# Delta-rule block inverse: staging of the inverse and merge operands rebuilt on cleared tiles with block-wise DMA instead of mask multiplies

A Trainium2 kernel in Tile, reviewed for correctness before it was run.

## The reference

~~~python
import math
import jax, jax.numpy as jnp
from jax import lax
import numpy as np
D_MODEL = 1024
BATCH = 1
SEQ = 512
DEPTH = 4
DEC_BATCH = 1
DEC_SEQ = 64
PAST_LEN = 256
CHUNK = 64
Q_BLOCK = 128
RMS_EPS = 1e-6
N_MIXERS = 3
N_POOL_LAYERS = (DEPTH + 2) // 3
N_DN_LAYERS = (DEPTH + 1) // 3
N_SB_LAYERS = DEPTH // 3
POOL_WINDOWS = (2, 4, 8, 16)
POOL_GROUPS = len(POOL_WINDOWS)
POOL_GC = D_MODEL // POOL_GROUPS
POOL_BUF = max(POOL_WINDOWS) - 1
DN_HEADS = 8
DN_DK = D_MODEL // DN_HEADS
DN_DV = D_MODEL // DN_HEADS
DN_KW = DN_HEADS * DN_DK
DN_VW = DN_HEADS * DN_DV
DN_QKV = 2 * DN_KW + DN_VW
DN_CONV = 4
SB_HEADS = 16
SB_DH = D_MODEL // SB_HEADS
D_FF = ((8 * D_MODEL // 3 + 127) // 128) * 128
FFN_CONV = 3
kernel_name = "hybrid_pool_gdn_stickbreak_stream_step"
def _rmsnorm(x, g):
    xf = x.astype(jnp.float32)
    y = xf * lax.rsqrt(jnp.mean(xf * xf, axis=-1, keepdims=True) + RMS_EPS)
    return (y * g.astype(jnp.float32)).astype(x.dtype)
def _l2norm(x):
    xf = x.astype(jnp.float32)
    return xf * lax.rsqrt(jnp.sum(xf * xf, axis=-1, keepdims=True) + RMS_EPS)
def _causal_dwconv(x, buf, w):
    width = w.shape[0]
    L = x.shape[1]
    xp = jnp.concatenate([buf.astype(x.dtype), x], axis=1)
    y = xp[:, 0:L] * w[0]
    for i in range(1, width):
        y = y + xp[:, i:i + L] * w[i]
    return y, xp[:, xp.shape[1] - (width - 1):]
def _pool_mixer(h, buf, w, scale, start):
    B, L, D = h.shape
    ext = jnp.concatenate([buf.astype(h.dtype), h], axis=1).astype(jnp.float32)
    cs = jnp.concatenate([jnp.zeros((B, 1, D), jnp.float32), jnp.cumsum(ext, axis=1)], axis=1)
    n_avail = (start + jnp.arange(L) + 1).astype(jnp.float32)
    hi = cs[:, POOL_BUF + 1:]
    means = []
    for g, win in enumerate(POOL_WINDOWS):
        sl = slice(g * POOL_GC, (g + 1) * POOL_GC)
        lo = cs[:, POOL_BUF + 1 - win:POOL_BUF + 1 - win + L, sl]
        cnt = jnp.minimum(n_avail, float(win))
        means.append((hi[..., sl] - lo) / cnt[None, :, None])
    d = jnp.concatenate(means, axis=-1) - ext[:, POOL_BUF:]
    y = jnp.einsum('blgc,gce->blge', d.reshape(B, L, POOL_GROUPS, POOL_GC), w.astype(jnp.float32))
    y = y.reshape(B, L, D) * scale.astype(jnp.float32)
    return y.astype(h.dtype), ext[:, ext.shape[1] - POOL_BUF:].astype(buf.dtype)
def _gated_delta_chunked(q, k, v, beta, g, s0, chunk):
    B, L, H, DK = q.shape
    DV = v.shape[-1]
    n = L // chunk
    def blk(t):
        t = t.reshape((B, n, chunk, H) + t.shape[3:])
        return jnp.moveaxis(jnp.swapaxes(t, 2, 3), 1, 0)
    q, k, v, beta, g = blk(q), blk(k), blk(v), blk(beta), blk(g)
    gc = jnp.cumsum(g, axis=-1)
    idx = jnp.arange(chunk)
    lower_incl = idx[:, None] >= idx[None, :]
    lower_strict = idx[:, None] > idx[None, :]
    diff = gc[..., :, None] - gc[..., None, :]
    decay_incl = jnp.exp(jnp.where(lower_incl, diff, -jnp.inf))
    decay_strict = jnp.where(lower_strict, decay_incl, 0.0)
    kb = k * beta[..., None]
    m = jnp.einsum('nbhid,nbhjd->nbhij', kb, k) * decay_strict
    eye = jnp.eye(chunk, dtype=jnp.float32)
    rhs = jnp.concatenate([v * beta[..., None], kb * jnp.exp(gc)[..., None]], axis=-1)
    sol = lax.linalg.triangular_solve(eye + m, rhs, left_side=True, lower=True, unit_diagonal=True)
    u, w = sol[..., :DV], sol[..., DV:]
    attn = jnp.einsum('nbhid,nbhjd->nbhij', q, k) * decay_incl
    qg = q * jnp.exp(gc)[..., None]
    kg = k * jnp.exp(gc[..., -1:] - gc)[..., None]
    glast = jnp.exp(gc[..., -1])
    def step(s, xs):
        u_c, w_c, qg_c, kg_c, attn_c, gl_c = xs
        v_new = u_c - jnp.einsum('bhck,bhkv->bhcv', w_c, s)
        o_c = jnp.einsum('bhck,bhkv->bhcv', qg_c, s) + jnp.einsum('bhij,bhjv->bhiv', attn_c, v_new)
        s = s * gl_c[..., None, None] + jnp.einsum('bhck,bhcv->bhkv', kg_c, v_new)
        return s, o_c
    s_fin, o = lax.scan(step, s0, (u, w, qg, kg, attn, glast))
    o = jnp.swapaxes(jnp.moveaxis(o, 0, 1), 2, 3).reshape(B, L, H, DV)
    return o, s_fin
def _gated_delta_mixer(h, conv_buf, s0, w_in, conv_w, a_log, dt_bias, norm_w, w_out, chunk):
    B, L, _ = h.shape
    proj = h @ w_in
    qkv, z, a, b = jnp.split(proj, [DN_QKV, DN_QKV + DN_VW, DN_QKV + DN_VW + DN_HEADS], axis=-1)
    qkv, new_conv = _causal_dwconv(qkv, conv_buf, conv_w)
    qkv = jax.nn.silu(qkv)
    q, k, v = jnp.split(qkv, [DN_KW, 2 * DN_KW], axis=-1)
    q = _l2norm(q.reshape(B, L, DN_HEADS, DN_DK)) * (DN_DK ** -0.5)
    k = _l2norm(k.reshape(B, L, DN_HEADS, DN_DK))
    v = v.reshape(B, L, DN_HEADS, DN_DV).astype(jnp.float32)
    beta = jax.nn.sigmoid(b.astype(jnp.float32))
    g = -jnp.exp(a_log.astype(jnp.float32)) * jax.nn.softplus(a.astype(jnp.float32) + dt_bias.astype(jnp.float32))
    o, s_new = _gated_delta_chunked(q, k, v, beta, g, s0.astype(jnp.float32), chunk)
    o = _rmsnorm(o, norm_w) * jax.nn.silu(z.reshape(B, L, DN_HEADS, DN_DV).astype(jnp.float32))
    y = o.reshape(B, L, DN_VW).astype(h.dtype) @ w_out
    return y, new_conv, s_new.astype(s0.dtype)
def _sb_attend(q, k, v, q_pos, k_pos):
    z = jnp.einsum('bqhd,bshd->bhqs', q, k).astype(jnp.float32) * (SB_DH ** -0.5)
    mask = k_pos[None, :] < q_pos[:, None]
    log_1m = jnp.where(mask, jax.nn.log_sigmoid(-z), 0.0)
    rest = lax.cumsum(log_1m, axis=3, reverse=True) - log_1m
    a = jnp.where(mask, jnp.exp(jax.nn.log_sigmoid(z) + rest), 0.0)
    return jnp.einsum('bhqs,bshd->bqhd', a, v.astype(jnp.float32))
def _sb_mixer(h, k_past, v_past, w_qkv, w_out, start):
    B, L, _ = h.shape
    q, k, v = jnp.split(h @ w_qkv, 3, axis=-1)
    q = q.reshape(B, L, SB_HEADS, SB_DH)
    k = k.reshape(B, L, SB_HEADS, SB_DH)
    v = v.reshape(B, L, SB_HEADS, SB_DH)
    if k_past is None:
        nq = L // Q_BLOCK
        qb = jnp.moveaxis(q.reshape(B, nq, Q_BLOCK, SB_HEADS, SB_DH), 1, 0)
        pb = jnp.arange(L).reshape(nq, Q_BLOCK)
        k_pos = jnp.arange(L)
        o = lax.map(lambda qp: _sb_attend(qp[0], k, v, qp[1], k_pos), (qb, pb))
        o = jnp.moveaxis(o, 0, 1).reshape(B, L, SB_HEADS, SB_DH)
    else:
        k_all = jnp.concatenate([k_past.astype(k.dtype), k], axis=1)
        v_all = jnp.concatenate([v_past.astype(v.dtype), v], axis=1)
        o = _sb_attend(q, k_all, v_all, start + jnp.arange(L), jnp.arange(k_all.shape[1]))
    y = o.reshape(B, L, SB_HEADS * SB_DH).astype(h.dtype) @ w_out
    return y, k, v
def _conv_ffn(h, buf, w_up, conv_w, conv_b, w_down):
    val, gate = jnp.split(h @ w_up, 2, axis=-1)
    gate, new_buf = _causal_dwconv(gate, buf, conv_w)
    return (jax.nn.silu(gate + conv_b) * val) @ w_down, new_buf
def _trunk(x, pool_bufs, dn_conv_bufs, dn_states, sb_k_past, sb_v_past, ffn_bufs, start, dn_chunk, p):
    n_pool, n_dnc, n_dn, n_k, n_v, n_ffn = [], [], [], [], [], []
    for i in range(DEPTH):
        kind, j = i % N_MIXERS, i // N_MIXERS
        h = _rmsnorm(x, p['mix_norm'][i])
        if kind == 0:
            y, buf = _pool_mixer(h, pool_bufs[j], p['pool_w'][j], p['pool_scale'][j], start)
            n_pool.append(buf)
        elif kind == 1:
            y, cbuf, s = _gated_delta_mixer(h, dn_conv_bufs[j], dn_states[j], p['dn_w_in'][j], p['dn_conv_w'][j],
                                            p['dn_a_log'][j], p['dn_dt_bias'][j], p['dn_norm'][j],
                                            p['dn_w_out'][j], dn_chunk)
            n_dnc.append(cbuf)
            n_dn.append(s)
        else:
            kp = None if sb_k_past is None else sb_k_past[j]
            vp = None if sb_v_past is None else sb_v_past[j]
            y, kn, vn = _sb_mixer(h, kp, vp, p['sb_w_qkv'][j], p['sb_w_out'][j], start)
            n_k.append(kn)
            n_v.append(vn)
        x = x + y
        h = _rmsnorm(x, p['ffn_norm'][i])
        y, fbuf = _conv_ffn(h, ffn_bufs[i], p['ffn_w_up'][i], p['ffn_conv_w'][i], p['ffn_conv_b'][i],
                            p['ffn_w_down'][i])
        n_ffn.append(fbuf)
        x = x + y
    y = _rmsnorm(x, p['final_norm'])
    return (y, jnp.stack(n_pool), jnp.stack(n_dnc), jnp.stack(n_dn), jnp.stack(n_k), jnp.stack(n_v),
            jnp.stack(n_ffn))
def setup_inputs(seed: int = 0) -> dict:
    key = jax.random.key(seed)
    ks = list(jax.random.split(key, 32))
    f32 = jnp.float32
    def nrm(k, shape, fan_in):
        return jax.random.normal(k, shape, f32) * (fan_in ** -0.5)
    def gain(k, shape):
        return 1.0 + 0.02 * jax.random.normal(k, shape, f32)
    dt = jnp.exp(jax.random.uniform(ks[20], (N_DN_LAYERS, DN_HEADS), f32, math.log(1e-3), math.log(1e-1)))
    return {
        "x_prompt": jax.random.normal(ks[0], (BATCH, SEQ, D_MODEL), f32),
        "x_sample": jax.random.normal(ks[1], (DEC_BATCH, DEC_SEQ, D_MODEL), f32),
        "state_pool": jax.random.normal(ks[2], (N_POOL_LAYERS, DEC_BATCH, POOL_BUF, D_MODEL), f32),
        "state_dn_conv": jax.random.normal(ks[3], (N_DN_LAYERS, DEC_BATCH, DN_CONV - 1, DN_QKV), f32),
        "state_dn": 0.1 * jax.random.normal(ks[4], (N_DN_LAYERS, DEC_BATCH, DN_HEADS, DN_DK, DN_DV), f32),
        "cache_sb_k": jax.random.normal(ks[5], (N_SB_LAYERS, DEC_BATCH, PAST_LEN, SB_HEADS, SB_DH), f32),
        "cache_sb_v": jax.random.normal(ks[6], (N_SB_LAYERS, DEC_BATCH, PAST_LEN, SB_HEADS, SB_DH), f32),
        "state_ffn_conv": jax.random.normal(ks[7], (DEPTH, DEC_BATCH, FFN_CONV - 1, D_FF), f32),
        "mix_norm": gain(ks[8], (DEPTH, D_MODEL)),
        "ffn_norm": gain(ks[9], (DEPTH, D_MODEL)),
        "final_norm": gain(ks[10], (D_MODEL,)),
        "pool_w": nrm(ks[11], (N_POOL_LAYERS, POOL_GROUPS, POOL_GC, POOL_GC), POOL_GC),
        "pool_scale": gain(ks[12], (N_POOL_LAYERS, D_MODEL)),
        "dn_w_in": nrm(ks[13], (N_DN_LAYERS, D_MODEL, DN_QKV + DN_VW + 2 * DN_HEADS), D_MODEL),
        "dn_conv_w": nrm(ks[14], (N_DN_LAYERS, DN_CONV, DN_QKV), DN_CONV),
        "dn_a_log": jnp.log(jax.random.uniform(ks[15], (N_DN_LAYERS, DN_HEADS), f32, 1.0, 16.0)),
        "dn_dt_bias": jnp.log(jnp.expm1(dt)),
        "dn_norm": gain(ks[16], (N_DN_LAYERS, DN_DV)),
        "dn_w_out": nrm(ks[17], (N_DN_LAYERS, DN_VW, D_MODEL), DN_VW),
        "sb_w_qkv": nrm(ks[18], (N_SB_LAYERS, D_MODEL, 3 * SB_HEADS * SB_DH), D_MODEL),
        "sb_w_out": nrm(ks[19], (N_SB_LAYERS, SB_HEADS * SB_DH, D_MODEL), SB_HEADS * SB_DH),
        "ffn_w_up": nrm(ks[21], (DEPTH, D_MODEL, 2 * D_FF), D_MODEL),
        "ffn_conv_w": nrm(ks[22], (DEPTH, FFN_CONV, D_FF), FFN_CONV),
        "ffn_conv_b": 0.01 * jax.random.normal(ks[23], (DEPTH, D_FF), f32),
        "ffn_w_down": nrm(ks[24], (DEPTH, D_FF, D_MODEL), D_FF),
    }
def reference(x_prompt, x_sample, state_pool, state_dn_conv, state_dn, cache_sb_k, cache_sb_v, state_ffn_conv,
              mix_norm, ffn_norm, final_norm, pool_w, pool_scale, dn_w_in, dn_conv_w, dn_a_log, dn_dt_bias,
              dn_norm, dn_w_out, sb_w_qkv, sb_w_out, ffn_w_up, ffn_conv_w, ffn_conv_b, ffn_w_down):
    p = dict(mix_norm=mix_norm, ffn_norm=ffn_norm, final_norm=final_norm, pool_w=pool_w, pool_scale=pool_scale,
             dn_w_in=dn_w_in, dn_conv_w=dn_conv_w, dn_a_log=dn_a_log, dn_dt_bias=dn_dt_bias, dn_norm=dn_norm,
             dn_w_out=dn_w_out, sb_w_qkv=sb_w_qkv, sb_w_out=sb_w_out, ffn_w_up=ffn_w_up, ffn_conv_w=ffn_conv_w,
             ffn_conv_b=ffn_conv_b, ffn_w_down=ffn_w_down)
    bp = x_prompt.shape[0]
    dtp = x_prompt.dtype
    zero_pool = jnp.zeros((N_POOL_LAYERS, bp, POOL_BUF, D_MODEL), dtp)
    zero_dnc = jnp.zeros((N_DN_LAYERS, bp, DN_CONV - 1, DN_QKV), dtp)
    zero_dn = jnp.zeros((N_DN_LAYERS, bp, DN_HEADS, DN_DK, DN_DV), state_dn.dtype)
    zero_ffn = jnp.zeros((DEPTH, bp, FFN_CONV - 1, D_FF), dtp)
    y_prompt, pool_p, dnc_p, dn_p, k_p, v_p, ffn_p = _trunk(
        x_prompt, zero_pool, zero_dnc, zero_dn, None, None, zero_ffn, 0, CHUNK, p)
    y_sample, pool_s, dnc_s, dn_s, k_s, v_s, ffn_s = _trunk(
        x_sample, state_pool, state_dn_conv, state_dn, cache_sb_k, cache_sb_v, state_ffn_conv,
        PAST_LEN, x_sample.shape[1], p)
    return (y_prompt, y_sample, pool_p, pool_s, dnc_p, dnc_s, dn_p, dn_s, k_p, k_s, v_p, v_s, ffn_p, ffn_s)
_drawn_inputs = setup_inputs
def setup_inputs(seed=0):
    import zlib
    import numpy as np
    out = dict(_drawn_inputs(seed))
    spreads = {}
    factors = {'final_norm': 8.531,
     'pool_scale': 2.677,
     'dn_norm': 19.631,
     'ffn_conv_b': 6.908,
     'cache_sb_k': 6.245,
     'cache_sb_v': 2.753}
    for name, (base, spread) in spreads.items():
        noise = np.random.default_rng([zlib.crc32(name.encode()), seed]).standard_normal(out[name].shape)
        drawn = base * np.exp(spread * noise) if base else spread * noise
        out[name] = __import__('jax').numpy.asarray(drawn.astype(out[name].dtype))
    for name, factor in factors.items():
        out[name] = (out[name] * factor).astype(out[name].dtype)
    return out
~~~

## The kernel before

This version passed the check below.

Parts that the change does not touch are left out, as marked.

~~~python
from collections import Counter, defaultdict
import heapq
from contextlib import ExitStack
import numpy as np
import concourse.bass as bass
import concourse.tile as tile
from concourse import mybir
F32 = mybir.dt.float32
F32R = mybir.dt.float32r
BF16 = mybir.dt.bfloat16
AF = mybir.ActivationFunctionType
ALU = mybir.AluOpType
PSUM = bass.MemoryType.PSUM
class Eng:
    def __init__(self, flow, name, obj):
        self.flow, self.name, self.obj = flow, name, obj
    def __getattr__(self, op):
        f = getattr(self.obj, op)
        def call(*a, **k):
            self.flow.charge(self.name, op, a, k)
            r = f(*a, **k)
            self.flow.log(r, op)
            if self.name in self.flow.ORDERED:
                prev = self.flow.prev.get(self.name)
                if prev:
                    self.flow.tc.add_manual_dep(r.ins, prev, mybir.DependencyInfo(mybir.DependencyClass.NoSync, mybir.DependencyReason.DATA), reason="keep_in_program_order")
# ... lines 27 to 29 left out
class Flow:
    LAT = 140.0
    LATS = {("PE", "A"): 197, ("PE", "V"): 197, ("PE", "PE"): 0, ("A", "A"): 143, ("A", "V"): 142, ("A", "G"): 200, ("A", "PE"): 260,
            ("V", "V"): 127, ("V", "A"): 128, ("V", "G"): 160, ("V", "PE"): 240, ("G", "G"): 102, ("G", "V"): 80, ("G", "A"): 80, ("G", "PE"): 195}
    INF = float("inf")
    TABLES = {"Exp": ("Exp", "Tanh"), "Tanh": ("Exp", "Tanh"), "Ln": ("Ln",), "Silu": ("Silu",)}
    ORDERED = ("PE", "V", "A", "G", "S")
# ... lines 37 to 71 left out
    def when(self, ap, eng=None):
# ... lines 73 to 76 left out
        L = self.LATS
# ... lines 78 to 119 left out
    def charge(self, eng, op, a, k):
# ... lines 121 to 150 left out
        w[:] = [x for x in w if not (lo <= x[0] and x[1] <= hi)]
        w.append((lo, hi, end, eng))
        for x in args:
            m = x.tensor.name
            self.la[m] = max(self.la[m], end + self.LAT)
    def log(self, r, op): pass
    def slots(self, tag, n):
        self.bufs[tag] = n
        self.rel[tag] = [0.0] * n
    def took(self, t, tag, cls=None):
        n = t.tensor.name
        assert self.live[tag] < self.bufs[tag], tag
        self.live[tag] += 1
        self.tag[n] = (tag, cls)
        if cls:
            self.cls[cls] += 1
        self.la[n] = heapq.heappop(self.rel[tag])
    def free(self, *ts):
        for t in ts:
            n = t.tensor.name
            tag, cls = self.tag.pop(n)
            self.live[tag] -= 1
            if cls:
                self.cls[cls] -= 1
            heapq.heappush(self.rel[tag], self.la[n])
    def spawn(self, gen, prio):
        self.seq += 1
        t = [prio, self.seq, gen, ()]
        self.tasks.append(t)
        return t
    def fire(self, name):
        self.ev[name] = True
    def ready(self, cond):
        r = 0.0
        for c in cond:
# ... lines 186 to 190 left out
            elif isinstance(c, tuple):
                tag, n = c[0], c[1]
                cls = c[2] if len(c) > 2 else None
                if self.live[tag] + n > self.bufs[tag] or (cls and self.cls[cls] + n > self.lim[cls]):
                    x = self.INF
                else:
# ... lines 197 to 226 left out
D=1024; KD=8; NT=576; HW=288; DFF=2816; NF=22
HALF=((0,288),(288,576))
XW=592
TN={'mat': 2,
# ... lines 231 to 233 left out
 'rec': 2,
 'cv': 6,
 'M': 2,
 'tu': 4,
 'tu_': 2,
 'mg': 3,
 'U': 2,
 'v': 2,
# ... lines 242 to 252 left out
 'w': 4,
 'order': 'k0 q0 q1 k1 k2 q2 k3 q3 v2 v0 v1 v3 k4 q4 k5 k6 q6 k7 q5 q7 z1 z0 z2 z3 v5 v4 v6 v7 z4 z5 z7 z6',
 'pa': 3,
 'pb': 2,
# ... lines 257 to 269 left out
SPV=1140.0
class Step:
    def __init__(self, ctx, tc, I, O):
# ... lines 273 to 275 left out
        self.cp=ctx.enter_context(tc.tile_pool(name="const",bufs=1))
        self.sp=ctx.enter_context(tc.tile_pool(name="sb",bufs=1))
        self.dp=ctx.enter_context(tc.tile_pool(name="dr",bufs=1,space=bass.MemoryType.DRAM))
        self.pp=ctx.enter_context(tc.tile_pool(name="ps",bufs=1,space=PSUM))
# ... lines 280 to 284 left out
    def _t(self,shape,dt,tag,cls=None):
        self.n+=1
        t=self.sp.tile(shape,dt,tag=tag,name=f"{tag}_{self.n}",bufs=self.f.bufs[tag])
        self.f.took(t,tag,cls)
        return t
    def a(self,dt=F32,cls=None): return self._t([128,608],dt,"a",cls)
    def b(self,dt=F32): return self._t([128,1160],dt,"b")
    def r(self): return self._t([128,1024],F32,"r")
    def q(self,dt=F32): return self._t([128,304],dt,"q")
    def d(self,cls): return self._t([128,128],F32,"d",cls)
    def s(self,shape,dt,tag,bufs):
        if tag not in self.f.bufs: self.f.slots(tag,bufs)
        return self._t(shape,dt,tag)
    def p(self,cls="c"):
        self.n+=1
        t=self.pp.tile([128,512],F32,tag="p",name=f"p{self.n}",bufs=8)
        self.f.took(t,"p",cls)
        return t
    def c(self,shape,dt,name): return self.cp.tile(shape,dt,tag=name,name=name)
    def dram(self,shape):
        self.n+=1
        return self.dp.tile(shape,F32,tag=f"d{self.n}",name=f"d{self.n}")
    def loader(self):
        for i,(src,nk,w) in enumerate(self.specs):
# ... lines 309 to 311 left out
            self.S.dma_start(out=v,in_=src)
            self.spl.append(self.f.spawn(self.splitter(raw,nk,w),40 if i>1 else 3))
            if i<2: self.f.fire(f"ld{i+2}")
            else: self.f.cur[0]=30
    def splitter(self,raw,nk,w):
# ... lines 317 to 321 left out
        self.A.activation(hl[:,0,:n],raw[:,:n],AF.Copy)
        self.wq.append((hl,nk,w))
        self.f.fire("w%d"%i)
        yield [hl]
# ... lines 326 to 343 left out
    def job(self,gen,*specs):
        self.specs+=specs
        self.jobs.append(gen)
    def gemm(self,P,w,c0,x,nk,halves=(0,1),need=None,spans=HALF,n=128,ks=None):
        mm=self.E.matmul
        for i in ks or range(nk):
# ... lines 350 to 354 left out
            s=i==0; e=i==nk-1
            wh,wl=w[:,0,i,c0:c0+n],w[:,1,i,c0:c0+n]
            for h in halves:
                a,b=spans[h]
                mm(P[h][:n,:b-a],wh,xh[:,a:b],start=s,stop=False)
                mm(P[h][:n,:b-a],wh,xl[:,a:b],start=False,stop=False)
            for h in halves:
                a,b=spans[h]
                mm(P[h][:n,:b-a],wl,xh[:,a:b],start=False,stop=e)
    def setup(self):
        nc=self.nc; I=self.I; V=self.V; S=self.S
        self.ident=self.c([128,128],F32,"c_ident")
        self.ones=self.c([128,128],F32,"ones"); V.memset(self.ones,1.0)
        self.one=self.ones[:,0:1]
        self.zero=self.c([128,1],BF16,"zero"); V.memset(self.zero,0.0)
        self.xh=[self.c([128,XW],F32R,f"xh{m}") for m in range(KD)]; self.xl=[self.c([128,XW],F32R,f"xl{m}") for m in range(KD)]
        self.gc=self.c([128,88],F32,"gains")
        self.lnexp(); self.rt=self.c([128,5],F32,"rt"); self.mh=self.c([128,5],F32,"mh"); V.memset(self.mh,-0.5)
        self.fc=[(self.c([128,88],F32,"fcw%d"%l),self.c([128,44],F32,"fst%d"%l)) for l in range(4)]
        self.idb=self.c([128,128],BF16,"idb")
    def setup2(self):
        I=self.I; V=self.V; S=self.S; later="x1"
        def load(name,prio):
            t=self.c([128,128],F32,name)
            def g():
                yield [later]
                S.dma_start(out=t,in_=I[name])
            self.f.spawn(g(),prio)
            return t
        for l in range(4):
            self.f.spawn(self.cols(self.fc[l][0],[(I["ffn_conv_w"][l].rearrange("i (j p) -> (i j) p",p=128),0,66),
                (I["ffn_conv_b"][l].rearrange("(j p) -> j p",p=128),66,22)],later),60+l)
            self.f.spawn(self.cols(self.fc[l][1],[(I["state_ffn_conv"][l,0].rearrange("i (j p) -> (i j) p",p=128),0,44)],later),60+l)
        self.m64=load("c_m64",72); self.m128=load("c_m128",72); self.mblk=load("c_mblk",72)
        def bf(name,shape,dt=BF16):
            t=self.c(shape,dt,name+"b")
            def g():
                yield [later]
                yield [("q",1)]
                r=self.q()
                S.dma_start(out=r[:,:shape[1]],in_=I[name])
                yield [r]
                V.tensor_copy(t,r[:,:shape[1]])
                self.f.free(r)
            self.f.spawn(g(),70)
            return t
        self.mpos=bf("c_dnpos",[128,128]); self.mneg=bf("c_dnneg",[128,128]); self.mkb=bf("c_sbmask",[128,192])
        self.ntri=bf("c_negtri",[128,128],F32R); self.none=self.c([128,128],F32R,"none")
        def g():
            yield [later]
            V.tensor_copy(self.idb,self.ident)
            V.tensor_scalar(out=self.none,in0=self.ones,scalar1=-1.0,scalar2=None,op0=ALU.mult)
        self.f.spawn(g(),71)
    def gains(self):
        I=self.I
        self.f.spawn(self.cols(self.gc[:,32:88],[(I["ffn_norm"].rearrange("l (m p) -> (l m) p",p=128),0,32),
            (I["final_norm"].rearrange("(m p) -> m p",p=128),32,8),
            (I["pool_scale"].rearrange("l (m p) -> (l m) p",p=128),40,16)],"pst"),6)
        yield from self.cols(self.gc[:,0:32],[(I["mix_norm"].rearrange("l (m p) -> (l m) p",p=128),0,32)],ev="gains")
    def cols(self,dst,parts,after=None,ev=None):
        n=sum(p[2] for p in parts)
        if after: yield [after]
        yield [("q",1)]
        r=self.q()
# ... lines 419 to 490 left out
    def rsqrt(self,out,s,scale):
        V,A=self.V,self.A; n=s.shape[1]
# ... lines 493 to 532 left out
    def outproj(self,W,o,st,nst,gbase,xin=None):
        specs=[(W[:,:,128*m:128*m+128],KD,128) for m in range(KD)]
        def gen():
            def part(w,P,ks): yield from self.gemm(P,w,0,lambda i:(o[i][:,0],o[i][:,1]),KD,need=lambda i,h:f"{st}:o{i}",ks=ks)
            for ms in ((0,1),(2,),(3,),(4,),(5,),(6,),(7,)):
                W=[]; P=[]
                for m in ms:
                    W.append((yield from self.wget()))
                    yield [("p",2,"g")]
                    P.append((self.p("g"),self.p("g")))
                    yield from part(W[-1][0],P[-1],range(KD-len(ms)+1))
                for i,m in enumerate(ms):
# ... lines 545 to 551 left out
    def ffn(self,l,st,nst,gnext):
        I=self.I; V,A,G=self.V,self.A,self.G
# ... lines 554 to 601 left out
        def up(j,stag):
            def gen():
# ... lines 604 to 609 left out
                if stag:
                    W=[]
                    for i in (0,1): W.append((yield from self.wget()))
                    P=[[None,None],[None,None]]; ps[j,0],ps[j,1]=P
                    for h in (0,1):
# ... lines 615 to 620 left out
                else:
                    for i in (0,1):
                        w,hl=yield from self.wget()
                        yield [("p",2,"g")]
                        P=[self.p("g"),self.p("g")]; ps[j,i]=P
# ... lines 626 to 629 left out
        def down(js,last):
# ... lines 631 to 633 left out
            def fin():
                for j in js: self.f.free(act.pop(j))
            def both():
                for mp in range(4):
                    w,hl=yield from self.wget()
                    for mi in (0,1):
                        m=2*mp+mi
                        yield [("p",2,"g")]
                        P=[self.p("g"),self.p("g")]
# ... lines 643 to 647 left out
            def stag():
                W={}
# ... lines 650 to 654 left out
                for h,m in seq[:4]:
                    if m%2==0: W[m//2]=yield from self.wget()
                    yield [("p",1,"g")]
                    P4.append([None,None]); P4[m][h]=self.p("g")
                    yield from part(P4[m],h,m,range(n-1))
                for i,(h,m) in enumerate(seq):
                    if i<4:
                        P=P4[i]
                        yield from part(P,h,m,(n-1,))
                    else:
                        if h==0 and m%2==0: W[m//2]=yield from self.wget()
                        yield [("p",1,"g")]
                        P=[None,None]; P[h]=self.p("g")
# ... lines 668 to 693 left out
    def start(self,st,gbase):
        I=self.I; V,A,G=self.V,self.A,self.G; f=self.f
        for m in range(KD): self.x[m]=self.a()
        ssq=self.ssq=self.c([128,2,5],F32,"ssq"); V.memset(ssq,1.0)
        R=[None]*5; left=[2]*5
# ... lines 699 to 728 left out
        PC=((0,256),(256,576)); part={1:0,4:1}; done=Counter()
        def load():
            for tb in range(5):
                n=128 if tb<4 else 64
# ... lines 733 to 758 left out
    def final(self,st):
        O=self.O; V,A,G=self.V,self.A,self.G; f=self.f
# ... lines 761 to 803 left out
    def pool(self,l,j,st,nst,gnext,after=None):
        I=self.I; O=self.O; V,A,G,S=self.V,self.A,self.G,self.S; mm=self.E.matmul; f=self.f
        PB=15; rt=self.rt
# ... lines 807 to 889 left out
        def run():
            w=[]
            for b in range(5):
# ... lines 893 to 895 left out
                for q in (0,1):
                    if b==0: w.append((yield from self.wget()))
                    yield [("p",1,"g")]
                    p=self.p("g")
# ... lines 900 to 913 left out
        def band(m,h):
            g=m//2; q=m//4
            yield [f"{st}:band"]+[f"{st}:y{b}:{q}" for b in ((0,1,2),(2,3,4))[h]]
            B=Bd[0][:,223*g:223*g+223]
# ... lines 918 to 920 left out
            p=self.p()
            mm(p[:,0:288],self.zero[:,0:1].to_broadcast([128,128]),self.zero[:,0:1].to_broadcast([128,288]),start=True,stop=False)
            if h==0:
                mm(p[:,0:143],yv[0],B[:,:143],start=False,stop=False)
# ... lines 925 to 942 left out
    def dn(self,l,st,nst,gnext):
        nc=self.nc; I=self.I; O=self.O; mm=self.E.matmul; T_=self.E.transpose; V=self.V; A=self.A; G=self.G; S=self.S; f=self.f
        W=I["dn_w_in"][0].rearrange("(k p) f -> p k f",p=128)
        SO=515
# ... lines 947 to 953 left out
        gh=[None]
        cc=[slice(128*c,128*c+128) for c in range(4)]; sm=slice(512,576); ss=slice(SO,SO+64)
        blocks=[(128*b,128*b+128) for b in range(4)]+[(512,576)]
        def prep():
# ... lines 958 to 971 left out
        def ab_post(P):
# ... lines 973 to 977 left out
            Y=Yt[:40,:NT]; t=t_[:40,:NT]; F=Ft[:,:NT]
# ... lines 979 to 1023 left out
        def ab_w():
# ... lines 1025 to 1035 left out
            f.free(rw)
            abw.append((w,hl)); f.fire(f"{st}:abw")
        f.spawn(ab_w(),20)
        def first(post):
# ... lines 1040 to 1054 left out
        def bank(h,mask,p,q,qo):
            sel=idr[:,h:h+1].to_broadcast([128,128])
            for t_,o,src,n in ((p,0,slice(0,512),512),(q,qo,sm,64)):
                mm(t_[:,o:o+n],sel,gh[0][:,src],start=True,stop=mask is None)
                if mask is not None:
# ... lines 1060 to 1062 left out
        def sums(sq,o):
            yield [sq[:,:o+64],("p",1)]
            q=self.p()
            for b in range(4): mm(q[:,b:b+1],sq[:,cc[b]],self.ones[:,0:1],start=True,stop=True)
            for r in (0,64): mm(q[r:r+64,4:5],sq[:,o:o+64],self.ones[:,0:1],start=True,stop=True)
            yield [q[:,:5]]
            return q
        def conv(t,P,d=None):
            rb=self.rb[st]
            yield [("a",2,"cv")]
            C=self.a(cls="cv"); c=self.a(cls="cv")
            G.memset(C[:,0:3],0.0); G.tensor_copy(C[:,515:518],cst_[:,t::24])
# ... lines 1075 to 1091 left out
            return c,C
        kq={}; Mt={}; dM={}; TU={}; Uf={}; vb={}; oo={}; dno={}
        def proj(t,post,prio):
            def gen():
                w,hl=yield from self.wget()
                yield [("p",2,"g")]
                P=[self.p("g"),self.p("g")]
# ... lines 1099 to 1125 left out
        def mat(h):
            k=kq[h][:,0]
            yield [k[:,:579],("a",1,"M"),("p",2),("t",1)]
            M=self.a(cls="M"); r=self.s([128,5],F32,"t",8)
            p=self.p(); q=self.p()
            G.memset(r,1.0)
            for c in range(4): mm(p[:,cc[c]],k[:,cc[c]],k[:,cc[c]],start=True,stop=True)
            mm(q[:64,:64],k[:,ss],k[:,ss],start=True,stop=True)
            yield [p,q[:64,:64],r,"@V"]
            for c in range(4): V.scalar_tensor_tensor(out=M[:,cc[c]],in0=p[:,cc[c]],scalar=1.0,in1=self.ident,op0=ALU.mult,op1=ALU.mult,accum_out=r[:,c:c+1])
            V.scalar_tensor_tensor(out=M[:64,sm],in0=q[:64,:64],scalar=1.0,in1=self.ident[:64,:64],op0=ALU.mult,op1=ALU.mult,accum_out=r[:64,4:5])
            V.tensor_scalar(out=r,in0=r,scalar1=4e-6,scalar2=None,op0=ALU.add)
            V.reciprocal(out=rk2[:,h],in_=r)
            G.tensor_tensor(out=r,in0=r,in1=mhalf,op=ALU.pow)
            yield [f"{st}:dec",("p",1)]
            p2=self.p()
            G.memset(M[64:128,sm],0.0)
            bank(h,self.mpos,p2,q,64)
            yield [r,rk2[:,h]]
# ... lines 1145 to 1148 left out
            yield [p2,q[:64,64:128],"@A"]
            for c in range(4): A.activation(M[:,cc[c]],p2[:,cc[c]],AF.Exp,scale=-1.0,bias=bE[:,c,h:h+1])
            A.activation(M[:64,sm],q[:64,64:128],AF.Exp,scale=-1.0,bias=bE[:64,4,h:h+1])
            f.free(p2)
            yield [M[:,:NT],"@V"]
            for c in range(4): V.scalar_tensor_tensor(out=M[:,cc[c]],in0=p[:,cc[c]],scalar=rk2[:,h,c:c+1],in1=M[:,cc[c]],op0=ALU.mult,op1=ALU.mult)
            V.scalar_tensor_tensor(out=M[:64,sm],in0=q[:64,:64],scalar=rk2[:64,h,4:5],in1=M[:64,sm],op0=ALU.mult,op1=ALU.mult)
            f.free(p,q)
            g=h//4; o=18*(h%4)
            if g not in dM: dM[g]=self.dram([72,32,32])
            d=dM[g]
            yield [M[:,:NT]]
            for b in range(4):
                S.dma_start(out=d[o:o+16].rearrange("(c b) i j -> b i c j",b=4)[b],
                    in_=M[32*b:32*b+32,:512].rearrange("p (c j) -> p c j",j=128)[:,:,32*b:32*b+32])
            for b in range(2): S.dma_start(out=d[o+16+b],in_=M[32*b:32*b+32,512+32*b:544+32*b])
            Mt[h]=self.dram([128,NT]); S.dma_start(out=Mt[h],in_=M[:,:NT])
            f.free(M)
            f.fire(f"{st}:M{h}")
        def inverse(g):
            yield [f"{st}:M{h}" for h in range(4*g,4*g+4)]
            yield [("h",1),("q",1)]
            hl=self._t([128,2,1024],F32,"h")
            if g: f.lim["w"]=4
            v3=lambda t: t.rearrange("p (i j) -> p i j",j=32)
            Bt,Tt=hl[:,0],hl[:,1]; MB,T=v3(Bt),v3(Tt)
            S.dma_start(out=MB[:72],in_=dM[g])
            G.memset(Tt[:72],0.0); G.memset(Tt[:72,0:1024:33],1.0)
            prt=self.q()
            yield [Bt,Tt]
            for j in range(31):
                yield ["@G"]
                n=31-j; w=j+1
                pr=prt[:72,:n*w].rearrange("p (a b) -> p a b",b=w)
                G.tensor_tensor(out=pr,in0=MB[:72,j+1:,j:j+1].to_broadcast([72,n,w]),in1=T[:72,j:j+1,:w].to_broadcast([72,n,w]),op=ALU.mult)
                G.tensor_tensor(out=T[:72,j+1:,:w],in0=T[:72,j+1:,:w],in1=pr,op=ALU.subtract)
            f.free(prt)
            yield [Tt,"@A"]
            A.activation(MB[:72],T[:72].rearrange("p i j -> p j i"),AF.Copy)
            r=[]
            for X,Xt in ((T,Tt),(MB,Bt)):
                d=self.dram([72,32,32])
                yield [Xt,("a",1,"tu"),("d",1,"tu_")]
                S.dma_start(out=d,in_=X[:72])
                c=self.a(cls="tu"); cs=self.d("tu_")
                cv=c[:,:512].rearrange("p (h c j) -> p h c j",h=4,c=4)
                for h in range(4): S.dma_start(out=cv[:,h],in_=d[18*h:18*h+16].rearrange("(c b) i j -> (b i) c j",b=4))
                S.dma_start(out=cs[:64].rearrange("p (h j) -> p h j",j=32),in_=d.rearrange("(h q) i j -> h q i j",q=18)[:,16:18].rearrange("h b i j -> (b i) h j"))
                r.append((c,cs))
            f.free(hl)
            TU[g]=r
            f.fire(f"{st}:inv{g}")
        def bc(m): return m.rearrange("p (a m) -> p a m",a=1).to_broadcast([128,4,128])
        def v4(t): return t[:,:512].rearrange("p (a m) -> p a m",m=128)
        def b32(t): return t.rearrange("p (b j) -> p b j",j=32)
        def merge(h):
            g=h//4; hh=h%4
            yield [f"{st}:inv{g}",("a",3,"mg"),("a",1,"U")]
            M=self.a(cls="mg"); S.dma_start(out=M[:,:NT],in_=Mt.pop(h))
            T=self.a(cls="mg"); U=self.a(cls="U"); P=self.a(cls="mg")
            (Tc,Ts),(Uc,Us)=TU[g]
            yield [Tc,Uc,Ts,Us,M,"@G"]
            G.tensor_tensor(out=v4(P),in0=v4(M),in1=bc(self.m64),op=ALU.mult)
            G.tensor_tensor(out=P[:64,sm],in0=M[:64,sm],in1=self.m64[:64,:64],op=ALU.mult)
            for X,Xc,Xs in ((U,Uc,Us),(T,Tc,Ts)):
                for c in range(4):
                    G.tensor_tensor(out=b32(X[:,cc[c]]),in0=Xc[:,128*hh+32*c:128*hh+32*c+32].rearrange("p (a j) -> p a j",a=1).to_broadcast([128,4,32]),in1=b32(self.mblk),op=ALU.mult)
                G.tensor_tensor(out=b32(X[:64,sm]),in0=Xs[:64,32*hh:32*hh+32].rearrange("p (a j) -> p a j",a=1).to_broadcast([64,2,32]),in1=b32(self.mblk[:64,:64]),op=ALU.mult)
            if hh==3: f.free(Tc,Ts,Uc,Us)
            yield [P,U,("p",2)]
            G.tensor_tensor(out=v4(M),in0=v4(M),in1=bc(self.m128),op=ALU.mult)
            p=self.p(); q=self.p()
            for c in cc: mm(p[:,c],P[:,c],U[:,c],start=True,stop=True)
            mm(q[:64,:64],P[:64,sm],U[:64,sm],start=True,stop=True)
            yield [p,q,"@A"]
            A.activation(P[:,:512],p,AF.Copy)
            A.activation(P[:64,sm],q[:64,:64],AF.Copy)
            yield [P,T]
            for c in cc: mm(p[:,c],T[:,c],P[:,c],start=True,stop=True)
            mm(q[:64,:64],T[:64,sm],P[:64,sm],start=True,stop=True)
            yield [p,q,"@V"]
            V.tensor_tensor(out=U[:64,sm],in0=U[:64,sm],in1=q[:64,:64],op=ALU.subtract)
            V.tensor_tensor(out=U[:,:512],in0=U[:,:512],in1=p,op=ALU.subtract)
            for c in cc: mm(q[:,c],P[:,c],T[:,c],start=True,stop=True)
            yield [q,"@V"]
            V.tensor_tensor(out=T[:,:512],in0=T[:,:512],in1=q,op=ALU.subtract)
            f.free(q)
            yield [U,M]
            for c in cc: mm(p[:,c],M[:,c],U[:,c],start=True,stop=True)
            yield [p,"@A"]
            A.activation(P[:,:512],p,AF.Copy)
            yield [P,T]
            for c in cc: mm(p[:,c],T[:,c],P[:,c],start=True,stop=True)
            yield [p,"@V"]
            V.tensor_tensor(out=U[:,:512],in0=U[:,:512],in1=p,op=ALU.subtract)
            f.free(p,T,P,M)
            Uf[h]=U
            f.fire(f"{st}:U{h}")
        def v_post(h):
            def g(P):
                c,_=yield from conv(16+h,P)
                yield [c[:,:579],("a",1,"v"),("d",1,"vs"),("p",2)]
                t=self.a(cls="v"); ts=self.d("vs")[:64]
                p=self.p(); q=self.p()
                for b in range(4): T_(p[:,cc[b]],c[:,cc[b]],self.ident)
                T_(q[:64,:128],c[:,ss],self.ident)
                yield [p,q,"@A"]
                yield [f"{st}:kn{h}"]
                for b in range(4): A.activation(t[:,cc[b]],p[:,cc[b]],AF.Copy,scale=vsc[:,h,b:b+1])
                A.activation(ts,q[:64,:128],AF.Copy,scale=vsc[:64,h,4:5])
                f.free(p,q,c)
# ... lines 1260 to 1263 left out
        def prep_rec(h):
# ... lines 1265 to 1267 left out
            yield [("a",2,"pr"),("a",1,"eg"),("p",2),("d",1,"ks"),("t",1)]
            at=self.a(cls="pr"); eg=self.a(cls="eg"); kg=self.a(cls="pr"); kgs=self.d("ks")[:64]; gl=self.s([128,5],F32,"t",8)
            p=self.p(); q=self.p()
            bank(h,self.mneg,p,q,0)
            yield [p,q,"@A"]
            for c in range(4): A.activation(at[:,cc[c]],p[:,cc[c]],AF.Exp,bias=ngc[:,c,h:h+1])
            A.activation(at[:64,sm],q[:64,:64],AF.Exp,bias=ngc[:64,4,h:h+1])
            yield [at]
            for c in cc: mm(p[:,c],k[:,c],q_[:,c],start=True,stop=True)
            mm(q[:64,:64],k[:,ss],q_[:,ss],start=True,stop=True)
            yield [p,q,"@V"]
            V.tensor_tensor(out=at[:,:512],in0=p,in1=at[:,:512],op=ALU.mult)
            V.tensor_tensor(out=at[:64,sm],in0=q[:64,:64],in1=at[:64,sm],op=ALU.mult)
            yield [at]
            bank(h,None,p,q,0)
            yield [p,q,"@A"]
            A.activation(eg[:,:512],p,AF.Exp)
            A.activation(eg[:,sm],q[:,:64],AF.Exp)
            yield [eg]
            for b in range(4): T_(p[:,cc[b]],k[:,cc[b]],self.ident)
            T_(q[:64,:128],k[:,ss],self.ident)
            G.tensor_copy(gl[:,0:4],eg[:,127:512:128]); G.tensor_copy(gl[:,4:5],eg[:,575:576])
            G.tensor_tensor(out=q_[:,:512],in0=q_[:,:512],in1=eg[:,:512],op=ALU.mult)
            G.tensor_tensor(out=q_[:,ss],in0=q_[:,ss],in1=eg[:,sm],op=ALU.mult)
            f.free(eg)
            yield [p,q,"@A"]
            for b in range(4): A.activation(kg[:,cc[b]],p[:,cc[b]],AF.Copy,scale=ekg[:,b,h:h+1])
            A.activation(kgs,q[:64,:128],AF.Copy,scale=ekg[:64,4,h:h+1])
            f.free(p,q)
            pre[h]=(at,kg,kgs,gl)
            f.fire(f"{st}:pre{h}")
        def rec(h):
            if h: yield [f"{st}:r{h-1}x"]
            yield [f"{st}:pre{h}",f"{st}:U{h}",f"{st}:v{h}"]
            t=kq.pop(h); k=t[:,0]; q_=t[:,1]; U=Uf.pop(h); vt,vs=vb.pop(h); at,kg,kgs,gl=pre.pop(h)
            yield [("p",1,"o"),("a",1,"o_"),("d",1,"S")]
            op=self.p("o"); o=self.a(cls="o_")
            s=self.d("S")
            S.dma_start(out=s,in_=I["state_dn"][0,0,h])
            for c in (4,0,1,2,3):
                if c<4: n=128; ks=k[:,cc[c]]; qs=q_[:,cc[c]]; us=U[:,cc[c]]; as_=at[:,cc[c]]; od=op[:,cc[c]]; vv=vt[:,cc[c]]; kk=kg[:,cc[c]]
                else: n=64; ks=k[:,ss]; qs=q_[:,ss]; us=U[:64,sm]; as_=at[:64,sm]; od=op[:,:64]; vv=vs; kk=kgs
                if c==0: s=None
                if s is not None:
# ... lines 1312 to 1344 left out
                if c==4:
                    S.dma_start(out=O["dn_s"][0,0,h],in_=s); f.free(s)
                    yield [op[:,:64],"@A"]
                    A.activation(o[:,sm],op[:,:64],AF.Copy)
                if c==1: f.fire(f"{st}:r{h}x")
            f.free(U,vt,vs,at,kg,kgs,gl,t)
# ... lines 1351 to 1354 left out
            yield [o,("a",1,"eg"),"@A"]
            sq=self.a(cls="eg")
            A.activation(sq[:,:NT],o[:,:NT],AF.Square)
            q=yield from sums(sq,512)
# ... lines 1359 to 1364 left out
            p=self.p()
            for i in range(4): mm(p[:,cc[i]],r[:,i:i+1].to_broadcast([128,128]),self.ident,start=True,stop=True)
            mm(q[:,128:192],r[:,4:5].to_broadcast([128,128]),self.ident[:,0:64],start=True,stop=True)
            f.free(r)
            yield [p,q[:,128:192],"@V"]
            V.scalar_tensor_tensor(out=o[:,:512],in0=p,scalar=nw,in1=o[:,:512],op0=ALU.mult,op1=ALU.mult)
            V.scalar_tensor_tensor(out=o[:,sm],in0=q[:,128:192],scalar=nw,in1=o[:,sm],op0=ALU.mult,op1=ALU.mult)
            f.free(p,q)
            oo[h]=o
            f.fire(f"{st}:on{h}")
        def z_post(h):
            def g(P):
                rb=self.rb[st]
                yield [("a",2,"cv")]
                z=self.a(cls="cv"); y=self.a(cls="cv")
                yield [P[0],P[1],"@V"]
                for i in (0,1):
# ... lines 1382 to 1389 left out
                yield [f"{st}:on{h}"]
                o=oo.pop(h)
                yield [o,z,"@V"]
                V.tensor_tensor(out=z[:,:NT],in0=o[:,:NT],in1=z[:,:NT],op=ALU.mult)
# ... lines 1394 to 1402 left out
            return g
        f.lim.update({k:TN[k] for k in ('cv','M','tu','tu_','mg','U','v','vs','pr','eg','ks','o_','S','rr')})
        def k_(h):
            if h: proj(8+h,qk_post(h,0),TN['pk'])
# ... lines 1407 to 1438 left out
    def sb(self,l,st,nst,gnext):
        I=self.I; O=self.O; f=self.f; V,A,G,S=self.V,self.A,self.G,self.S; mm=self.E.matmul; T_=self.E.transpose
        W=I["sb_w_qkv"][0].rearrange("(k p) f -> p k f",p=128)
# ... lines 1442 to 1456 left out
        EE={}; vt={}; pv={}; pk={}; qT={}; kT={}; kP={}; oo={}
# ... lines 1458 to 1464 left out
        def v_ev(q,b,p):
            yield [f"{st}:rt"]
            yield [p[:,:256],"@A"]
            v,v4=vt[q]
            A.activation(v4[:,:256] if b==4 else v[:,256*b:256*b+256],p[:,:256],AF.Copy,scale=rt[:,b:b+1])
            f.free(p)
            c0=256*q
            if b==3: S.dma_start(out=O["v_p"][0,0].rearrange("(b p) h d -> p b (h d)",p=128)[:,:,c0:c0+256],in_=v[:,:1024].rearrange("p (b c) -> p b c",c=256))
            if b==4:
                S.dma_start(out=O["v_s"][0,0].rearrange("p h d -> p (h d)")[:,c0:c0+256],in_=v4[64:128,:256])
                f.fire(f"{st}:v{q}")
        def values(q):
            def gen():
                self.spg=TN['SPG2']
                w=[]
                for i in (0,1): w.append((yield from self.wget()))
                yield [("b",1),("q",1)]
                vt[q]=(self.b(),self.q())
# ... lines 1483 to 1497 left out
        HS=(slice(0,64),slice(64,128))
# ... lines 1499 to 1562 left out
        def proj(which,p_):
            def gen():
                w,hl=yield from self.wget()
                yield [("p",2,"g")]
                P=[self.p("g"),self.p("g")]
# ... lines 1568 to 1574 left out
        def attend(p_,e):
# ... lines 1576 to 1631 left out
            for i in order:
# ... lines 1633 to 1635 left out
                if i==2:
                    ps+=[(z[2][:,256+64*b:320+64*b],kp[:,256*e+128*b:256*e+128*b+128],slice(512,576)) for b in (0,1)]
                    ps.append((z[2][:,384:448],k_[e][:,448:576],slice(512,576)))
                sc(*ps)
                for b in ((0,),(1,3),(2,))[i]: diag(b)
# ... lines 1641 to 1668 left out
        def av(p_):
            yield [f"{st}:E{p_}:0",f"{st}:E{p_}:1",f"{st}:v{p_//2}",f"{st}:past{p_//2}"]
            v,v4=vt[p_//2]; pt=pv[p_//2]
            E=[EE.pop((p_,e)) for e in (0,1)]
            yield [v,v4[:,:256],pt,("p",2)]+[E[e][i][:,:wid[i]] for e in (0,1) for i in range(3)]
            op=self.p(); os_=self.p()
            h=[(slice(64*e,64*e+64),128*(p_%2)+64*e) for e in (0,1)]
            for b in (0,1):
                for e,(hs,c0) in enumerate(h): mm(os_[hs,0:64],pt[:,256*b+c0:256*b+c0+64],E[e][2][:,256+64*b:320+64*b],start=b==0,stop=False)
            for e,(hs,c0) in enumerate(h): mm(os_[hs,0:64],v4[:,c0:c0+64],E[e][2][:,384:448],start=False,stop=True)
            for b in (0,1,2,3):
                i,c,n=reg[b]
                for e,(hs,c0) in enumerate(h): mm(op[hs,128*b:512],v[:,256*b+c0:256*b+c0+64],E[e][i][:,c:c+n],start=b==0,stop=b==3)
            f.free(*E[0].values(),*E[1].values())
            if p_%2: f.free(v,v4,pt)
            yield [("b",1)]
            t=oo[p_]=self.b(F32R).rearrange("p (l n) -> p l n",l=2)
# ... lines 1686 to 1707 left out
    def run(self,A="P0 F0 D1 F1 S2 F2 P3 F3 E"):
        A=A.split()
        self.setup()
        gb=lambda s: None if s=="E" else (32 if s[0]=="F" else 0)+8*int(s[1])
        self.start(A[0],gb(A[0]))
        for st,nst in zip(A,A[1:]):
            l=int(st[1]); g=gb(nst)
            if st[0]=="P": self.pool(l,l//3,st,nst,g,after="P0:done" if l else None)
            if st[0]=="F": self.ffn(l,st,nst,g)
            if st[0]=="D": self.dn(l,st,nst,g)
            if st[0]=="S": self.sb(l,st,nst,g)
        self.final(A[-1])
        self.f.spawn(self.loader(),1)
        self.f.spawn(self.worker(),100)
        self.setup2()
        self.f.run()
def consts():
    c={}
    c["c_ident"]=np.eye(128,dtype=np.float32)
    B=np.zeros((128,4,223),np.float32)
    s,t=np.arange(128)[:,None],np.arange(143)[None,:]
    for g in range(4):
        w=2<<g
        B[:,g,:143]=((t>=s)&(t-s<w))/w-(t==s)
        B[:,g,143:159]=((t>=s)&(t-s<w))[:,:16]*(1/np.minimum(np.arange(16)+1,w)-1/w)
        u=np.concatenate([np.arange(64),np.arange(-15,0)])[:,None]; v=np.arange(64)[None,:]
        B[:79,g,159:]=((v>=u)&(v-u<w))/w-(v==u)
    c["c_band"]=B.reshape(128,892)
    i=np.arange(128); I_,J_=i[:,None],i[None,:]
    c["c_dnpos"]=np.where(J_>=I_,1e30,0).astype(np.float32)
    c["c_dnneg"]=np.where(J_<I_,-1e30,0).astype(np.float32)
    c["c_m64"]=((I_//64==J_//64)&(I_//32>J_//32)).astype(np.float32)
    c["c_m128"]=((I_>=64)&(J_<64)).astype(np.float32)
    c["c_mblk"]=(I_//32==J_//32).astype(np.float32)
    d=np.zeros((128,3),np.float32); d[0:8,0]=1; d[32:40,0]=-1
    c["c_dncst"]=d
    i=np.arange(128)
    c["c_negtri"]=-(i[:,None]>i[None,:]).astype(np.float32)
    m=np.zeros((128,192),np.float32)
    m[:,:128]=np.where(i[:,None]>=i[None,:],-1e30,0)
    m[:,128:]=np.where(i[:,None]<64,-1e30,np.where(i[:,None]-64>=np.arange(64)[None],-1e30,0))
    c["c_sbmask"]=m
    return c
def hybrid_stream_step(tc,I,O):
    with ExitStack() as ctx:
        Step(ctx,tc,I,O).run()
_INS=['x_prompt','x_sample','state_pool','state_dn_conv','state_dn','cache_sb_k','cache_sb_v','state_ffn_conv',
      'mix_norm','ffn_norm','final_norm','pool_w','pool_scale','dn_w_in','dn_conv_w','dn_a_log','dn_dt_bias',
      'dn_norm','dn_w_out','sb_w_qkv','sb_w_out','ffn_w_up','ffn_conv_w','ffn_conv_b','ffn_w_down']
_OUTS=[('y_p',(1,512,1024)),('y_s',(1,64,1024)),('pool_p',(2,1,15,1024)),('pool_s',(2,1,15,1024)),
       ('dnc_p',(1,1,3,3072)),('dnc_s',(1,1,3,3072)),('dn_p',(1,1,8,128,128)),('dn_s',(1,1,8,128,128)),
       ('k_p',(1,1,512,16,64)),('k_s',(1,1,64,16,64)),('v_p',(1,1,512,16,64)),('v_s',(1,1,64,16,64)),
       ('ffn_p',(4,1,2,2816)),('ffn_s',(4,1,2,2816))]
def kernel(**inputs):
    import concourse.bacc as _bacc
    import concourse.tile as _tile
    from concourse.bass_utils import run_bass_kernel_spmd as _run
    nc=_bacc.Bacc("TRN2",target_bir_lowering=False,num_devices=1)
    arrays,I,O={},{},{}
    for name in _INS:
        arrays[f"in_{name}_dram"]=np.ascontiguousarray(inputs[name])
    arrays.update(consts())
    for name,a in arrays.items():
        ap=nc.dram_tensor(name,a.shape,mybir.dt.from_np(a.dtype),kind="ExternalInput").ap()
        I[name[3:-5] if name.startswith("in_") else name]=ap
    for i,(name,shape) in enumerate(_OUTS):
        O[name]=nc.dram_tensor(f"out_{i}_dram",shape,F32,kind="ExternalOutput").ap()
# ... lines 1775 to 1779 left out
~~~

## The change

The merge of the 32x32 triangular inverses into 128x128 ones used to load whole tiles and multiply them on GpSimd by three constant 0/1 masks. This version clears P, U, T and M with memsets and has the sync queue DMA only the needed sub-blocks from DRAM into place. `inverse` now just writes the two inverse arrays to DRAM and hands over their handles. That removes the masks, their loads, the "tu" staging tiles and most of the GpSimd multiplies.

~~~diff
--- before.py
+++ after.py
@@ -384,9 +384,8 @@
         for l in range(4):
             self.f.spawn(self.cols(self.fc[l][0],[(I["ffn_conv_w"][l].rearrange("i (j p) -> (i j) p",p=128),0,66),
                 (I["ffn_conv_b"][l].rearrange("(j p) -> j p",p=128),66,22)],later),60+l)
             self.f.spawn(self.cols(self.fc[l][1],[(I["state_ffn_conv"][l,0].rearrange("i (j p) -> (i j) p",p=128),0,44)],later),60+l)
-        self.m64=load("c_m64",72); self.m128=load("c_m128",72); self.mblk=load("c_mblk",72)
         def bf(name,shape,dt=BF16):
             t=self.c(shape,dt,name+"b")
             def g():
                 yield [later]
@@ -1185,46 +1184,37 @@
             f.free(prt)
             yield [Tt,"@A"]
             A.activation(MB[:72],T[:72].rearrange("p i j -> p j i"),AF.Copy)
             r=[]
-            for X,Xt in ((T,Tt),(MB,Bt)):
+            for X in (Tt,Bt):
                 d=self.dram([72,32,32])
-                yield [Xt,("a",1,"tu"),("d",1,"tu_")]
+                yield [X]
                 S.dma_start(out=d,in_=X[:72])
-                c=self.a(cls="tu"); cs=self.d("tu_")
-                cv=c[:,:512].rearrange("p (h c j) -> p h c j",h=4,c=4)
-                for h in range(4): S.dma_start(out=cv[:,h],in_=d[18*h:18*h+16].rearrange("(c b) i j -> (b i) c j",b=4))
-                S.dma_start(out=cs[:64].rearrange("p (h j) -> p h j",j=32),in_=d.rearrange("(h q) i j -> h q i j",q=18)[:,16:18].rearrange("h b i j -> (b i) h j"))
-                r.append((c,cs))
+                r.append(d)
             f.free(hl)
             TU[g]=r
             f.fire(f"{st}:inv{g}")
-        def bc(m): return m.rearrange("p (a m) -> p a m",a=1).to_broadcast([128,4,128])
-        def v4(t): return t[:,:512].rearrange("p (a m) -> p a m",m=128)
-        def b32(t): return t.rearrange("p (b j) -> p b j",j=32)
+        def blk(X,c0,n): return X[:,c0:c0+n].rearrange("p (c j) -> p c j",j=128)
         def merge(h):
             g=h//4; hh=h%4
             yield [f"{st}:inv{g}",("a",3,"mg"),("a",1,"U")]
-            M=self.a(cls="mg"); S.dma_start(out=M[:,:NT],in_=Mt.pop(h))
-            T=self.a(cls="mg"); U=self.a(cls="U"); P=self.a(cls="mg")
-            (Tc,Ts),(Uc,Us)=TU[g]
-            yield [Tc,Uc,Ts,Us,M,"@G"]
-            G.tensor_tensor(out=v4(P),in0=v4(M),in1=bc(self.m64),op=ALU.mult)
-            G.tensor_tensor(out=P[:64,sm],in0=M[:64,sm],in1=self.m64[:64,:64],op=ALU.mult)
-            for X,Xc,Xs in ((U,Uc,Us),(T,Tc,Ts)):
-                for c in range(4):
-                    G.tensor_tensor(out=b32(X[:,cc[c]]),in0=Xc[:,128*hh+32*c:128*hh+32*c+32].rearrange("p (a j) -> p a j",a=1).to_broadcast([128,4,32]),in1=b32(self.mblk),op=ALU.mult)
-                G.tensor_tensor(out=b32(X[:64,sm]),in0=Xs[:64,32*hh:32*hh+32].rearrange("p (a j) -> p a j",a=1).to_broadcast([64,2,32]),in1=b32(self.mblk[:64,:64]),op=ALU.mult)
-            if hh==3: f.free(Tc,Ts,Uc,Us)
-            yield [P,U,("p",2)]
-            G.tensor_tensor(out=v4(M),in0=v4(M),in1=bc(self.m128),op=ALU.mult)
+            P=self.a(cls="mg"); U=self.a(cls="U"); T=self.a(cls="mg"); M=self.a(cls="mg")
+            for X in (P,U,T,M): G.memset(X[:,:NT],0.0)
+            D_=Mt.pop(h)
+            for i in (0,64): S.dma_start(out=blk(P,0,512)[i+32:i+64,:,i:i+32],in_=blk(D_,0,512)[i+32:i+64,:,i:i+32])
+            S.dma_start(out=P[32:64,512:544],in_=D_[32:64,512:544])
+            for X,d in ((U,TU[g][1]),(T,TU[g][0])):
+                for b in range(4): S.dma_start(out=blk(X,0,512)[32*b:32*b+32,:,32*b:32*b+32],in_=d[18*hh:18*hh+16].rearrange("(c b) i j -> b i c j",b=4)[b])
+                for b in (0,1): S.dma_start(out=X[32*b:32*b+32,512+32*b:544+32*b],in_=d[18*hh+16+b])
+            S.dma_start(out=blk(M,0,512)[64:128,:,0:64],in_=blk(D_,0,512)[64:128,:,0:64])
+            yield [P[:,:NT],U[:,:NT],("p",2)]
             p=self.p(); q=self.p()
             for c in cc: mm(p[:,c],P[:,c],U[:,c],start=True,stop=True)
             mm(q[:64,:64],P[:64,sm],U[:64,sm],start=True,stop=True)
             yield [p,q,"@A"]
             A.activation(P[:,:512],p,AF.Copy)
             A.activation(P[:64,sm],q[:64,:64],AF.Copy)
-            yield [P,T]
+            yield [P,T[:,:NT]]
             for c in cc: mm(p[:,c],T[:,c],P[:,c],start=True,stop=True)
             mm(q[:64,:64],T[:64,sm],P[:64,sm],start=True,stop=True)
             yield [p,q,"@V"]
             V.tensor_tensor(out=U[:64,sm],in0=U[:64,sm],in1=q[:64,:64],op=ALU.subtract)
@@ -1735,11 +1725,8 @@
     c["c_band"]=B.reshape(128,892)
     i=np.arange(128); I_,J_=i[:,None],i[None,:]
     c["c_dnpos"]=np.where(J_>=I_,1e30,0).astype(np.float32)
     c["c_dnneg"]=np.where(J_<I_,-1e30,0).astype(np.float32)
-    c["c_m64"]=((I_//64==J_//64)&(I_//32>J_//32)).astype(np.float32)
-    c["c_m128"]=((I_>=64)&(J_<64)).astype(np.float32)
-    c["c_mblk"]=(I_//32==J_//32).astype(np.float32)
     d=np.zeros((128,3),np.float32); d[0:8,0]=1; d[32:40,0]=-1
     c["c_dncst"]=d
     i=np.arange(128)
     c["c_negtri"]=-(i[:,None]>i[None,:]).astype(np.float32)
~~~

## The check

The check is the build for the chip, then a run in the instruction-level simulator with its race detector on. The run must end, and the outputs must be finite and agree with the reference within bounds. The ways it can end:

A. it passes
B. a data race: two accesses to the same memory (SBUF, PSUM or DRAM) that nothing orders, a PSUM bank conflict among them
C. a semaphore race: a wait that different increments can meet, or an increment or clear that is not ordered with a wait and can change what the wait sees
D. deadlock or hang: instructions wait on each other for ever, whether the build finds the cycle, the simulator stops, or the run times out
E. NaN or inf turns up in an output or on the way
F. wrong values: finite, but they differ from the reference by more than the check allows
G. a read of memory that was never written or still holds another tile's data, or an access out of bounds
H. the build refuses the kernel: no space, an operand or instruction that the hardware rules do not allow, or a check of the builder such as low-precision accumulation
I. the chip stops the program with an error

## The review, before the run

**Block placement.**
- The old `c_m64` kept rows 32–63 by columns 0–31 of each 64-block. The new copy is `[i+32:i+64,:,i:i+32]` for i = 0 and 64, over four chunks. The sample block is `P[32:64,512:544]`. Both match.
- `c_m128` kept rows 64–127 by columns 0–63, and `blk(M,0,512)[64:128,:,0:64]` is that region. M is only used over `cc`, so its zero tail is harmless.
- Old U and T held `X[32b+i,128c+32b+j] = d[18hh+4c+b,i,j]` after the `mblk` multiply. The new source `rearrange("(c b) i j -> b i c j",b=4)[b]`, shape [32,4,32], lands at `[32*b:32*b+32,:,32*b:32*b+32]`: the same elements.
- The sample blocks at 18hh+16+b also agree.
- `r` appends Tt's array, then Bt's. `TU[g][1]` to U and `TU[g][0]` to T keeps the old pairing.

**Uninitialised reads.**
- All four tiles get `G.memset(X[:,:NT],0.0)`, and every later matmul reads inside 0:576. P's and T's sample parts are read on rows 0–63 only.
- `dM` rows are fully written: 4 heads × 18 blocks = 72. `X[:72]` covers exactly the rows that the memset and the activation wrote.
- `Mt[h]` is written whole, including rows 64–127 of the sample columns, which `mat` cleared.

**Ordering.**
- Each block DMA overlaps its tile's memset, so Tile orders the GpSimd write before it. The DMA targets within a tile are disjoint. PE waits for memset and DMAs through the same tracking.
- The Trainium skill's page "DMA: Bandwidth & Descriptors" says that queue order does not make a DMA read see an earlier DMA's write. The DRAM round trip therefore relies on DRAM tile tracking. The old code already relied on it for `d`, `dM` and `Mt`; only the read slices are new.
- `f.free(hl)` follows both outgoing DMAs in emission order, and the slot's next writer must wait for them.

**Slots and deadlock.**
- `merge` still asks for three "mg" and one "U". First writes follow P, U, T, M in one loop, the same order as the allocations.
- "tu" and "tu_" no longer take slots, so pressure on "a" falls by up to two tiles. Their `TN` keys still exist for `f.lim.update`.
- S and G stay in program order, and each new wait points to an earlier instruction, so no cycle appears.
- DMAs per merge rise to 2+1+12+1 = 16. That costs time on the sync queue but breaks no count.

**Access patterns.**
- The SBUF sides in `merge` are [32,4,32] for the chunk copies of P, U and T, [64,4,64] for M and [32,32] for the sample blocks, with dim 0 as partitions and later steps inside the row. This satisfies the partition rule on the skill's page "SBUF — State Buffer".
- `mat` already uses the same [32,4,32] shape to write `dM`.

**PSUM and numerics.** Banks p and q and their use are unchanged. Exact zeros replace finite values times zero, so values should be the same.

**Removed names.** `m64`, `m128`, `mblk`, `bc`, `v4` and `b32` have no remaining use in the shown code. In `sb`, `v4` is a local of its own. A use in an omitted line would stop the build.

**Least trusted place.** `S.dma_start(out=d,in_=X[:72])` now has `X` in `(Tt,Bt)`. The source is [72,1024], while `d` is [72,32,32]. The old loop passed the three-dimensional views T and MB, so the shapes agreed.
- The counts are equal: 72 × 1024 = 72 × 32 × 32 = 73,728. `d` is contiguous, so the byte order is the same.
- Lowering needs only a merge of the last two dims. A builder that insists on identical shapes would refuse it, and no shown line settles that. Equal counts and trivially mergeable dims make acceptance more likely.

A second, smaller doubt is the changed emission timing in the Flow scheduler, where an `assert self.live[tag] < self.bufs[tag]` could trip. Lower pressure on "a" argues against it.

Chances: A 0.70, B 0.02, C 0.01, D 0.04, E 0.01, F 0.04, G 0.03, H 0.14, I 0.01.

Forecast: A.

## The result

The version passed the check. It also gave the right result on a Trainium2 chip.

## Why

**Cleared tiles.** The first merge matmuls to read P, U, T and M read more of them than the DMAs fill. `for X in (P,U,T,M): G.memset(X[:,:NT],0.0)` covers columns 0 to 575, and no merge matmul reads past that. The block DMAs write inside the same range, so each overlaps its tile's memset and must follow it. Without the clear, P would have held data only in the blocks that its three DMAs fill; the simulator fills never-written memory with NaN and refuses most reads of bytes that still belong to an earlier tile. With the DMAs emitted ahead of the memset, the blocks would have been wiped to zero: finite but wrong.

**Blocks equal to the old masks.**
- `c_m64` was 1 where `(I_//64==J_//64)&(I_//32>J_//32)`. That is rows 32–63 by columns 0–31 and rows 96–127 by columns 64–95. The loop `for i in (0,64)` copies `[i+32:i+64,:,i:i+32]`, and `P[32:64,512:544]` is the sample piece.
- `c_m128` was rows 64–127 by columns 0–63. The copy `blk(M,0,512)[64:128,:,0:64]` is that region.
- For U and T, `"(c b) i j -> b i c j"` at index `b` puts block 4c+b on the diagonal at rows 32b of chunk c. The old mask product kept the same elements.

**Head offsets.** The source rows are 18hh to 18hh+17 with hh at most 3, so the last row is 71 of 72. Writing `h` for `hh` would give 18·4 = 72 for head 4, which is past the end.

**Pairing.** `for X in (Tt,Bt)` fills `r` with the inverse and then its transpose. U takes `TU[g][1]` and T takes `TU[g][0]`, as the old `(Tc,Ts),(Uc,Us)` did. A swap would have kept every shape and given wrong values.

**DRAM round trip.** `S.dma_start(out=d,in_=X[:72])` is followed by several partial reads of `d`, and `Mt` is read in pieces. Both are DRAM tiles from a tile pool, so Tile's dependency tracking orders each read after the write. The event `f.fire(f"{st}:inv{g}")` only puts the emission in that order. The old code used the same kind of round trip for `d`, `dM` and `Mt`. `f.free(hl)` comes after both outgoing DMAs in code order.

**Slots.** `merge` still asks for `("a",3,"mg"),("a",1,"U")`, and first writes follow the order of allocation: P, U, T, M. The staging tiles of class `tu` (up to two of tag `a`) and `tu_` (up to two of tag `d`) are no longer taken. A deadlock over slots is found when the kernel is built, and the build completed.

**Shapes of the outgoing copy.** The source `X[:72]` is [72,1024] and `d` is [72,32,32]. The passing run shows that the builder takes this pair. The row is contiguous on both sides, so 1024 elements fill 32×32 in order, and the agreeing outputs fit that.

**Not settled.** No run with a part left out is shown, so the faults described above are not run. The scheduler's omitted lines are not visible. Whether the version is faster is not shown.

## On a chip

The many small DMAs through DRAM need a wait between write and read, since the Trainium skill's page "DMA: Bandwidth & Descriptors" says that a shared queue does not order a read after an earlier write and only the full completion semaphore does. Tile's tracking of the DRAM tiles is what supplies that wait here. The check's race detector covers DRAM and the version passed it, and the stated correct result on a Trainium2 chip agrees, for the timings of that run.

## The review in hindsight

The forecast was right. The step that decided it was working each copied block back to the mask it replaced, for example `i = 0 and 64` against `c_m64`, and then closing the rest of each tile with "All four tiles get `G.memset(X[:,:NT],0.0)`". Together these show that the operands are the old products with the zeros written in advance.

The review named the [72,1024] against [72,32,32] copy as the place of least trust. It said that no shown line settles acceptance and gave a refusal 0.14. That was a fair reading: equal element counts and contiguous rows made the values safe, but no printed line showed that the builder takes unequal ranks.

The statement "each new wait points to an earlier instruction" agrees with the completed build and run, though it was asserted more than worked out. Listing the memsets, the DMAs on S and the slot releases in code order would have supported it.

## What to carry to other kernels

When mask multiplies are replaced by copying only the wanted blocks, derive each block's row and column range from the mask's formula, then check that the clear covers every byte the later reads touch and comes before the copies. Check the source offsets at the largest index, and check which array goes to which operand, because no shape check catches a swap of equal shapes. When tiles make a round trip through DRAM in pieces, confirm that the buffer is one that the dependency tracking knows, since queue order alone does not order the DMAs.
